# A change to a kernel

A Trainium2 kernel in Tile. Each change is traced through the code before it is run; then its result is given, and at the end why.

## The inputs

From the reference program:

~~~python
D_MODEL = 1024
BATCH = 1
SEQ = 2048
DEPTH = 1
N_META = 16
CHUNK = 64
N_PAD = CHUNK - N_META
DN_HEADS = 4
DN_DK = 128
DN_DV = 128
CONV_K = 4
GLA_HEADS = 4
GLA_DK = 64
GLA_DV = 128
GLA_RANK = 16
GLA_NORMALIZER = 16.0
D_FF = 4 * D_MODEL
EPS = 1e-6
DN_QK = DN_HEADS * DN_DK
DN_V = DN_HEADS * DN_DV
GLA_QK = GLA_HEADS * GLA_DK
GLA_V = GLA_HEADS * GLA_DV
MIX_WIDTH = DN_V + GLA_V
SPLITS = (DN_QK, DN_QK, DN_V, DN_V, DN_HEADS, DN_HEADS, GLA_QK, GLA_QK, GLA_V, GLA_V, GLA_RANK)
IN_WIDTH = DN_QK * 2 + DN_V * 2 + DN_HEADS * 2 + GLA_QK * 2 + GLA_V * 2 + GLA_RANK
kernel_name = "hymba_gdn_gla_hybrid"
_drawn_inputs = setup_inputs
def setup_inputs(seed: int = 0) -> dict:
    key = jax.random.key(seed)
    ks = jax.random.split(key, 20)
    f32 = jnp.float32
    x = jax.random.normal(ks[0], (BATCH, SEQ, D_MODEL), f32)
    meta_tokens = jax.random.normal(ks[1], (N_META, D_MODEL), f32)
    norm1_g = 1.0 + 0.02 * jax.random.normal(ks[2], (DEPTH, D_MODEL), f32)
    w_in = jax.random.normal(ks[3], (DEPTH, D_MODEL, IN_WIDTH), f32) * D_MODEL ** -0.5
    conv_w = jax.random.normal(ks[4], (DEPTH, CONV_K, 2 * DN_QK + DN_V), f32) * CONV_K ** -0.5
    a_log = jnp.log(jax.random.uniform(ks[5], (DEPTH, DN_HEADS), f32, 1.0, 16.0))
    dt = jnp.exp(jax.random.uniform(ks[6], (DEPTH, DN_HEADS), f32, math_log(0.001), math_log(0.1)))
    dt_bias = dt + jnp.log(-jnp.expm1(-dt))
    dn_norm_g = 1.0 + 0.02 * jax.random.normal(ks[7], (DEPTH, DN_DV), f32)
    gla_w2 = jax.random.normal(ks[8], (DEPTH, GLA_RANK, GLA_QK), f32) * GLA_RANK ** -0.5
    gla_b = 0.01 * jax.random.normal(ks[9], (DEPTH, GLA_QK), f32)
    gla_norm_g = 1.0 + 0.02 * jax.random.normal(ks[10], (DEPTH, GLA_DV), f32)
    w_out = jax.random.normal(ks[11], (DEPTH, MIX_WIDTH, D_MODEL), f32) * MIX_WIDTH ** -0.5
    norm2_g = 1.0 + 0.02 * jax.random.normal(ks[12], (DEPTH, D_MODEL), f32)
    w_up = jax.random.normal(ks[13], (DEPTH, D_MODEL, D_FF), f32) * D_MODEL ** -0.5
    w_down = jax.random.normal(ks[14], (DEPTH, D_FF, D_MODEL), f32) * D_FF ** -0.5
    final_norm_g = 1.0 + 0.02 * jax.random.normal(ks[15], (D_MODEL,), f32)
    return {"x": x, "meta_tokens": meta_tokens, "norm1_g": norm1_g, "w_in": w_in, "conv_w": conv_w,
            "a_log": a_log, "dt_bias": dt_bias, "dn_norm_g": dn_norm_g, "gla_w2": gla_w2, "gla_b": gla_b,
            "gla_norm_g": gla_norm_g, "w_out": w_out, "norm2_g": norm2_g, "w_up": w_up, "w_down": w_down,
            "final_norm_g": final_norm_g}
def setup_inputs(seed=0):
    import zlib
    import numpy as np
    out = dict(_drawn_inputs(seed))
    spreads = {}
    factors = {'dn_norm_g': 7.003,
     'gla_b': 8.0,
     'gla_norm_g': 6.291,
     'norm2_g': 3.431,
     'final_norm_g': 2.85}
    for name, (base, spread) in spreads.items():
        noise = np.random.default_rng([zlib.crc32(name.encode()), seed]).standard_normal(out[name].shape)
        drawn = base * np.exp(spread * noise) if base else spread * noise
        out[name] = __import__('jax').numpy.asarray(drawn.astype(out[name].dtype))
    for name, factor in factors.items():
        out[name] = (out[name] * factor).astype(out[name].dtype)
    return out
~~~

## The kernel

This version passes the check below. Parts that the changes do not touch are left out, as marked.

~~~python
from contextlib import ExitStack
import numpy as np
import concourse.bass as bass
import concourse.tile as tile
from concourse import mybir
from concourse._compat import with_exitstack
F32 = mybir.dt.float32
F32R = mybir.dt.float32r
I32 = mybir.dt.int32
AF = mybir.ActivationFunctionType
ALU = mybir.AluOpType
PSUM = bass.MemoryType.PSUM
DRAM = bass.MemoryType.DRAM
D = 1024
SEQ = 2048
NMETA = 16
EPS = 1e-6
TB = 512
NB = SEQ // TB
C = 128
NCH = SEQ // C
NK = D // 128
NTOK = 390
NEG = -1.0e30
HP = 300
SH = 2.0**-24
_x = (np.cos(np.pi * (np.arange(4000) + 0.5) / 4000) + 1) / 2
LOG1P = [
    float(c)
    for c in np.polynomial.Chebyshev.fit(_x, np.log1p(_x) / _x, 9, domain=[0, 1])
    .convert(kind=np.polynomial.Polynomial)
    .coef
]
@with_exitstack
def hybrid_kernel(ctx: ExitStack, tc: tile.TileContext, I: dict, out: bass.AP):
    nc = tc.nc
    V, A, G, T = nc.vector, nc.scalar, nc.gpsimd, nc.tensor
    cp = ctx.enter_context(tc.tile_pool(name="const", bufs=1))
    dp = ctx.enter_context(tc.tile_pool(name="scratch", bufs=1, space=DRAM))
    mmp = ctx.enter_context(tc.tile_pool(name="mmp", bufs=4, space=PSUM))
    wp = ctx.enter_context(tc.tile_pool(name="wts", bufs=2))
    wk = ctx.enter_context(tc.tile_pool(name="work", bufs=2))
    def const(name, shape, src=None, dt=F32):
        t = cp.tile(shape, dt, name=name)
        if src is not None:
            nc.sync.dma_start(out=t, in_=src)
        return t
    ident = const("ident", [128, 128])
    ones = const("ones", [128, 128])
    G.memset(ones, 1.0)
    def mm(name):
        return mmp.tile([128, 512], F32, name=name, tag="mm")
    def h4(t):
        return t.rearrange("p (h c) -> p h c", h=4)
    def t512(name):
        return wk.tile([128, 512], F32, name=name, tag="t512", bufs=4)
    def k4(name, q=wk):
        return q.tile([128, D], F32, name=name, tag="k4", bufs=4)
    def av(name, dt=F32, q=wk):
        return q.tile([128, TB + 4], dt, name=name, tag="av", bufs=8)
    def act(name, q=wk):
        hi = q.tile([128, TB], F32R, name=f"{name}h", tag="ah", bufs=8)
        lo = q.tile([128, TB], F32R, name=f"{name}l", tag="al", bufs=8)
        return hi, lo
    def rsqrt(pool, name, ss, p, n, scale, eps, r=None):
        u = pool.tile([128, n], F32, name=f"{name}_u", tag=f"rsu{n}")
        V.tensor_scalar(out=u[:p], in0=ss, scalar1=scale, scalar2=eps, op0=ALU.mult, op1=ALU.add)
        if r is None:
            r = pool.tile([128, n], F32, name=f"{name}_r", tag=f"rsr{n}")
        G.tensor_tensor(out=r[:p], in0=u[:p], in1=mhalf[:p, 0:n], op=ALU.pow)
        return r
    mhalf = const("mhalf", [128, 16])
    G.memset(mhalf, -0.5)
    def wchunk(src, n, q=wp, eng=V):
        raw = wp.tile([128, 2, 512], F32, name="wraw", tag="wr", bufs=3)
        nc.sync.dma_start(out=raw[:, :, 0:n], in_=src)
        hi = q.tile([128, 2, 512], F32R, name="whi", tag="wh")
        lo = q.tile([128, 2, 512], F32R, name="wlo", tag="wl")
        with tc.high_priority(offset=HP):
            A.copy(out=hi[:, :, 0:n], in_=raw[:, :, 0:n])
            eng.tensor_tensor(
                out=lo[:, :, 0:n], in0=raw[:, :, 0:n], in1=hi[:, :, 0:n].bitcast(F32), op=ALU.subtract
            )
        return raw, hi, lo
    def split(src, hi, lo, scale=None):
        if scale is None:
            A.copy(out=hi, in_=src)
            V.tensor_tensor(out=lo, in0=src, in1=hi.bitcast(F32), op=ALU.subtract)
        else:
            A.activation(out=hi, in_=src, func=AF.Copy, scale=scale)
            V.scalar_tensor_tensor(out=lo, in0=src, scalar=scale, in1=hi.bitcast(F32), op0=ALU.mult, op1=ALU.subtract)
    def mm3(o, a, b, first, last):
        (ah, al), (bh, bl) = a, b
        T.matmul(o, lhsT=ah, rhs=bh, start=first, stop=False)
        T.matmul(o, lhsT=ah, rhs=bl, start=False, stop=False)
        T.matmul(o, lhsT=al, rhs=bh, start=False, stop=last)
    qkv_d = [dp.tile([128, 12, TB], F32, name=f"qkv_d{b}") for b in range(NB)]
    gv_d = [dp.tile([4, 128, 512], F32, name=f"gv_d{b}") for b in range(NB)]
    gate_d = [dp.tile([4, 128, 1024], F32, name=f"gate_d{b}") for b in range(NB)]
    gla_d = [dp.tile([128, 6, TB], F32, name=f"gla_d{b}") for b in range(NB)]
    gcr_d = [dp.tile([16, 128], F32, name=f"gcr_d{b}") for b in range(NB)]
    gcm_d = dp.tile([4, NMETA], F32, name="gcm_d")
    mix_d = [dp.tile([128, 8, TB], F32, name=f"mix_d{b}") for b in range(NB)]
    scan = ctx.enter_context(ExitStack())
    bps = scan.enter_context(tc.tile_pool(name="bps", bufs=4, space=PSUM))
    bp = scan.enter_context(tc.tile_pool(name="scan", bufs=1))
    def ps(name):
        return bps.tile([128, 512], F32, name=name, tag="ps")
    tri = bp.tile([128, 128], F32, name="tri")
    madd = bp.tile([128, 128], F32, name="madd")
    mint = bp.tile([128, 128], I32, name="mint")
    beta = [bp.tile([128, 4, 4], F32, name=f"beta{b}") for b in range(NB)]
    gct = [bp.tile([128, 4, 4], F32, name=f"gct{b}") for b in range(NB)]
    beta_m = bp.tile([NMETA, 1, 4], F32, name="beta_m")
    gct_m = bp.tile([NMETA, 1, 4], F32, name="gct_m")
    S = bp.tile([128, 4, 128], F32, name="S")
    Sg = bp.tile([128, 4, 128], F32, name="Sg")
    G.memset(Sg, 0.0)
    kqv_m = bp.tile([128, 12, NMETA], F32, name="kqv_m")
    gla_m = bp.tile([128, 4, NMETA], F32, name="gla_m")
    gv_m = bp.tile([NMETA, 512], F32, name="gv_m")
    def phase_a(b, kc, late=None):
        convw, tails, g1, ealog, dtb, w2, gb, rmask = kc
        meta = b == 0
        def log1p(e, p, shape, tag):
            q = t512("l1p") if shape == [512] else wk.tile([128] + shape, F32, name="l1p", tag=tag)
            V.tensor_scalar(out=q[:p], in0=e, scalar1=LOG1P[-1], scalar2=None, op0=ALU.mult)
            for ck in LOG1P[-2::-1]:
                yield False
                V.scalar_tensor_tensor(out=q[:p], in0=q[:p], scalar=ck, in1=e, op0=ALU.add, op1=ALU.mult)
            return q
        hT = {}
        def normless(k):
            if k not in hT:
                xk = t512("xk")
                nc.sync.dma_start(out=xk, in_=I["xT"][b, k])
                hT[k] = act("h")
                split(xk, *hT[k], g1[:, k : k + 1])
            return hT[k]
        rt = wk.tile([128, 4], F32, name="rt", tag="rt")
        rb = wk.tile([128, 512], F32, name="rb", tag="rb", bufs=1)
        if meta:
            hm = wk.tile([128, NK, 32], F32, name="hm", tag="hm", bufs=1)
            G.memset(hm, 0.0)
            nc.sync.dma_start(out=hm[:, :, 0:NMETA], in_=I["metaT"])
            V.tensor_tensor(
                out=hm[:, :, 0:NMETA], in0=hm[:, :, 0:NMETA], in1=g1.unsqueeze(2).broadcast_to([128, NK, NMETA]), op=ALU.mult
            )
            eq = wk.tile([128, 2, NMETA], F32, name="eq", tag="eq", bufs=1)
        def stats():
            if late is not None:
                late(0)
            ss = wk.tile([128, 4], F32, name="ss", tag="ss")
            for t in range(4):
                xt = k4("xt")
                r0 = b * TB + t * 128
                nc.sync.dma_start(out=xt, in_=I["x"][r0 : r0 + 128, :])
                A.activation(out=xt, in_=xt, func=AF.Square, accum_out=ss[:, t : t + 1])
            rsqrt(wk, "n1", ss, 128, 4, 1.0 / D, EPS, rt)
            pb = mm("rstd_bc")
            for t in range(4):
                dg = wk.tile([128, 128], F32, name="dg", tag="dg")
                G.tensor_scalar(out=dg, in0=ident, scalar1=rt[:, t : t + 1], scalar2=None, op0=ALU.mult)
                T.matmul(pb[:, t * 128 : (t + 1) * 128], lhsT=ones, rhs=dg, start=True, stop=True)
            A.copy(out=rb, in_=pb)
            if meta:
                xm = k4("xm")
                G.memset(xm, 0.0)
                for q in range(4):
                    nc.sync.dma_start(out=xm[32 * q : 32 * q + NMETA, :], in_=I["meta"])
                ssm = wk.tile([128, 1], F32, name="ssm", tag="ssm", bufs=1)
                A.activation(out=xm, in_=xm, func=AF.Square, accum_out=ssm)
                rm = rsqrt(wk, "n1m", ssm, 128, 1, 1.0 / D, EPS)
                for half in range(2):
                    c0 = 64 * half
                    V.tensor_tensor(
                        out=eq[:, half, :], in0=ident[:, c0 : c0 + NMETA], in1=ident[:, c0 + 32 : c0 + 32 + NMETA], op=ALU.add
                    )
                V.tensor_scalar(out=eq, in0=eq, scalar1=rm, scalar2=None, op0=ALU.mult)
        stages = []
        def step(between):
            for job in list(stages):
                if between or not job[1]:
                    job[1] = next(job[0], None)
                    if job[1] is None:
                        stages.remove(job)
        def group(src, n, chan, evac, on_done, meta_n=0, on_meta=None, mid=None):
            banks = [mm("pa") for _ in range(4)]
            pm = ps("pmeta") if meta_n else None
            mh = meta_n // 2
            for kk in range(4):
                raw, wh, wl = wchunk(src[kk], n, eng=G if kk in (1, 2) else V)
                for j in range(4):
                    for k2 in range(2):
                        k = 2 * kk + k2
                        js = slice(j * 128, (j + 1) * 128)
                        h = normless(k)
                        w = (wh[:, k2, 0:n], wl[:, k2, 0:n])
                        if chan:
                            mm3(banks[j], [x[:, js] for x in w], h, k == 0, k == NK - 1)
                        else:
                            mm3(banks[j][:, 0:n], [x[:, js] for x in h], w, k == 0, k == NK - 1)
                step(False)
                for q in range(4 if meta_n else 0):
                    half, k2 = divmod(q, 2)
                    T.matmul(
                        pm[32 * q : 32 * q + 32, 0:mh],
                        lhsT=hm[:, 2 * kk + k2, :],
                        rhs=raw[:, k2, half * mh : (half + 1) * mh],
                        start=kk == 0,
                        stop=kk == 3,
                    )
            if mid is not None:
                mid()
            if meta_n:
                sb = k4("msb")
                V.tensor_copy(out=sb[:, 0:mh], in_=pm[:, 0:mh])
                po = ps("pmeta2")
                if chan:
                    for j in range(4):
                        c0 = j % 2 * 128
                        T.matmul(
                            po[:, j * NMETA : (j + 1) * NMETA], lhsT=sb[:, c0 : c0 + 128], rhs=eq[:, j // 2, :], start=True, stop=True
                        )
                else:
                    for half in range(2):
                        T.matmul(po[0:NMETA, half * mh : (half + 1) * mh], lhsT=eq[:, half, :], rhs=sb[:, 0:mh], start=True, stop=True)
                on_meta(po)
            st = [evac(j, banks[j]) for j in range(4)]
            step(True)
            for j in range(4):
                on_done(j, st[j])
        def scalars(sm, p, nt, bt, gc, gcr):
            w = [128, nt, 4]
            def tl(name):
                return wk.tile(w, F32, name=name, tag="sm4", bufs=8)
# ... lines 237 to 246 left out
            V.tensor_scalar(out=g[:p], in0=g[:p], scalar1=-1.0, scalar2=None, op0=ALU.mult)
            yield True
            pg = mm("pgc")
            n = nt * 4
            T.matmul(pg[:p, 0:n], lhsT=tri[:p, :p], rhs=g[:p].rearrange("p a b -> p (a b)"), start=True, stop=True)
            V.tensor_copy(out=gc[:p].rearrange("p a b -> p (a b)"), in_=pg[:p, 0:n])
            yield True
            pr = mm("pgr")
            T.transpose(pr[0:n, 0:p], gc[:p].rearrange("p a b -> p (a b)"), ident[:p, :p])
            row = wk.tile([16, 128], F32, name="gcrow", tag="gcrow", bufs=1)
            V.tensor_copy(out=row[0:n, 0:p], in_=pr[0:n, 0:p])
            nc.sync.dma_start(out=gcr, in_=row[0:n, 0:p])
        def gla_decay(sm, p, nt, dst, done=None):
            n = nt * p
            yield True
            pt = mm("pglr")
            for t in range(nt):
                T.transpose(pt[0:16, t * 128 : t * 128 + p], sm[:p, t, 8:24], ident[:p, :p])
            glrT = k4("glrT")[0:16]
            A.copy(out=glrT[:, 0:n], in_=pt[0:16, 0:n])
            for j in range(2):
                yield True
                px = mm("pgla")
                T.matmul(px[:, 0:n], lhsT=w2[:, j * 128 : (j + 1) * 128], rhs=glrT[:, 0:n], start=True, stop=True)
                x = t512("glx")
                V.tensor_scalar(out=x[:, 0:n], in0=px[:, 0:n], scalar1=gb[:, j : j + 1], scalar2=None, op0=ALU.add)
                e = t512("gle")
                A.activation(out=e[:, 0:n], in_=x[:, 0:n], func=AF.Abs)
                A.activation(out=e[:, 0:n], in_=e[:, 0:n], func=AF.Exp, scale=-1.0)
                l = yield from log1p(e[:, 0:n], 128, [512] if n == 512 else [n], f"l1p_{n}")
                V.scalar_tensor_tensor(out=x[:, 0:n], in0=x[:, 0:n], scalar=0.0, in1=l[:, 0:n], op0=ALU.min, op1=ALU.subtract)
                V.tensor_tensor_scan(out=dst[j], data0=rmask[:, 0:n], data1=x[:, 0:n], initial=0.0, op0=ALU.mult, op1=ALU.add)
            if done is not None:
                done()
        sm = wk.tile([128, 4, 24], F32, name="sm", tag="sm")
        def evac_tok(t, pt):
            st = av("tok")
            A.activation(out=st[:, 0:NTOK], in_=pt[:, 0:NTOK], func=AF.Copy, scale=rt[:, t : t + 1])
            return st
        def gate_piece(y, t, c0, n):
            th = t512("gth")
            A.activation(out=th[:, 0:n], in_=y, func=AF.Tanh, scale=0.5)
            V.scalar_tensor_tensor(out=th[:, 0:n], in0=th[:, 0:n], scalar=1.0, in1=y, op0=ALU.add, op1=ALU.mult)
            nc.sync.dma_start(out=gate_d[b][t][:, c0 : c0 + n], in_=th[:, 0:n])
        def done_t0(t, st):
            V.tensor_copy(out=sm[:, t, :], in_=st[:, 0:24])
            nc.sync.dma_start(out=gv_d[b][t][:, 0:366], in_=st[:, 24:NTOK])
        def decays():
            bb = k4("bb").rearrange("p (j c) -> p j c", j=2)
            jobs = [
                scalars(sm, 128, 4, beta[b], gct[b], gcr_d[b]),
                gla_decay(sm, 128, 4, [bb[:, 0, :], bb[:, 1, :]], lambda: nc.sync.dma_start(out=gla_d[b][:, 4:6, :], in_=bb)),
            ]
            if meta:
                jobs.append(scalars(smm, NMETA, 1, beta_m, gct_m, gcm_d))
                jobs.append(gla_decay(smm, NMETA, 1, [gla_m[:, 2, :], gla_m[:, 3, :]]))
            stages.extend([g, next(g)] for g in jobs)
        def done_t1(t, st):
            nc.sync.dma_start(out=gv_d[b][t][:, 366:512], in_=st[:, 0:146])
            gate_piece(st[:, 146:NTOK], t, 0, 244)
        def meta_t0(pm):
            V.tensor_copy(out=smm[:NMETA, 0, :], in_=pm[:NMETA, 0:24])
            V.tensor_copy(out=gv_m[:, 0:366], in_=pm[:NMETA, 24:390])
        def meta_t1(pm):
            V.tensor_copy(out=gv_m[:, 366:512], in_=pm[:NMETA, 0:146])
        def evac_g(j, pt):
            st = av("gqk")
            V.scalar_tensor_tensor(out=st[:, 0:TB], in0=pt, scalar=0.125 if j < 2 else 1.0, in1=rb, op0=ALU.mult, op1=ALU.mult)
            return st
        def done_g(j, st):
            nc.sync.dma_start(out=gla_d[b][:, j, :], in_=st[:, 0:TB])
        def meta_g(pm):
            V.tensor_copy(out=gla_m[:, 0:2, :], in_=pm[:, 2 * NMETA : 4 * NMETA].rearrange("p (a b) -> p a b", a=2))
        def conv_group(i):
            def meta_c(pm):
                V.tensor_copy(
                    out=raw_m[:, 4 * i : 4 * i + 4, 3:], in_=pm[:, 0 : 4 * NMETA].rearrange("p (a b) -> p a b", a=4)
                )
                V.tensor_copy(out=tails[:, 4 * i : 4 * i + 4, :], in_=raw_m[:, 4 * i : 4 * i + 4, NMETA:])
                y = wk.tile([128, 4, NMETA], F32, name="ym", tag="ym")
                z = wk.tile([128, 4, NMETA], F32, name="zm", tag="zm")
                for q in range(4):
                    o = y if q == 0 else z
                    V.tensor_tensor(
                        out=o,
                        in0=raw_m[:, 4 * i : 4 * i + 4, q : q + NMETA],
                        in1=convw[:, 4 * i : 4 * i + 4, q : q + 1].broadcast_to([128, 4, NMETA]),
                        op=ALU.mult,
                    )
                    if q:
                        V.tensor_tensor(out=y, in0=y, in1=z, op=ALU.add)
                A.activation(out=z, in_=y, func=AF.Tanh, scale=0.5)
                V.scalar_tensor_tensor(
                    out=kqv_m[:, 4 * i : 4 * i + 4, :], in0=z, scalar=1.0, in1=y, op0=ALU.add, op1=ALU.mult
                )
            def evac_c(j, pt):
                raw = av("craw")
                V.tensor_tensor(out=raw[:, 3 : TB + 3], in0=pt, in1=rb, op=ALU.mult)
                return raw
            def done_c(j, raw):
                m = 4 * i + j
                V.tensor_copy(out=raw[:, 0:3], in_=tails[:, m, :])
                V.tensor_copy(out=tails[:, m, :], in_=raw[:, TB : TB + 3])
                y = t512("cy")
                A.activation(out=y, in_=raw[:, 0:TB], func=AF.Copy, scale=convw[:, m, 0:1])
                for q in range(1, 4):
                    V.scalar_tensor_tensor(
                        out=y, in0=raw[:, q : q + TB], scalar=convw[:, m, q : q + 1], in1=y, op0=ALU.mult, op1=ALU.add
                    )
                th = t512("cth")
                A.activation(out=th, in_=y, func=AF.Tanh, scale=0.5)
                V.scalar_tensor_tensor(out=y, in0=th, scalar=1.0, in1=y, op0=ALU.add, op1=ALU.mult)
                nc.sync.dma_start(out=qkv_d[b][:, m, :], in_=y)
            group(I["wch"][i], 512, True, evac_c, done_c, 512 if meta else 0, meta_c)
        if meta:
            smm = wk.tile([128, 1, 24], F32, name="smm", tag="smm", bufs=1)
            raw_m = wk.tile([128, 12, NMETA + 3], F32, name="raw_m", tag="raw_m", bufs=1)
            G.memset(raw_m, 0.0)
        group(I["wtk"][0], NTOK, False, evac_tok, done_t0, NTOK if meta else 0, meta_t0, stats)
        if late is not None:
            late(1)
        decays()
        for i in range(3):
            conv_group(i)
        if late is not None:
            late(2)
        group(I["wch"][3], 512, True, evac_g, done_g, 512 if meta else 0, meta_g)
        group(I["wtk"][1], NTOK, False, evac_tok, done_t1, 146 if meta else 0, meta_t1)
        group(I["wtk"][2], NTOK, False, evac_tok, lambda t, st: gate_piece(st[:, 0:NTOK], t, 244, NTOK))
        group(I["wtk"][3], NTOK, False, evac_tok, lambda t, st: gate_piece(st[:, 0:NTOK], t, 634, NTOK))
        assert not stages
    def b2k(name, tag, bufs, dt=F32):
        return bp.tile([128, 4, 128], dt, name=name, tag=tag, bufs=bufs)
    ATs = [bp.tile([128, 4, 128], F32, name=f"AT{i}") for i in range(1)]
    V4s = [bp.tile([128, 4, 128], F32, name=f"V4{i}") for i in range(2)]
    for t in ATs + V4s:
        G.memset(t, 0.0)
    def bc4(a, n, p=128):
        return a.unsqueeze(2).broadcast_to([p, 4, n])
    def dn_pre(c):
        p = C if c is not None else NMETA
        r = {}
        gcb = b2k("gcb", "gcb", 2)
        if c is not None:
            b, t = divmod(c, 4)
            kqv = bp.tile([128, 12, 128], F32, name="kqv", tag="kqv", bufs=2)
# ... lines 393 to 402 left out
        ss = bp.tile([128, 8], F32, name="ss8", tag="ss8", bufs=2)
        sq = b2k("sq", "tmp", 6)
# ... lines 405 to 416 left out
        nkh = bp.tile([128, 4], F32, name="nkh", tag="nkh", bufs=2)
        V.tensor_scalar(out=nkh[:p], in0=ss[:p, 0:4], scalar1=0.5, scalar2=2 * EPS, op0=ALU.mult, op1=ALU.add)
        V.tensor_tensor(out=nkh[:p], in0=nkh[:p], in1=rk[:p, 0:4], op=ALU.mult)
        brk2 = bp.tile([128, 4], F32, name="brk2", tag="brk2", bufs=3)
        V.tensor_tensor(out=brk2[:p], in0=rk[:p, 0:4], in1=rk[:p, 0:4], op=ALU.mult)
        V.tensor_tensor(out=brk2[:p], in0=brk2[:p], in1=bt[:p], op=ALU.mult)
        nbrk2 = bp.tile([128, 4], F32, name="nbrk2", tag="nbrk2", bufs=2)
        V.tensor_scalar(out=nbrk2[:p], in0=brk2[:p], scalar1=-1.0, scalar2=None, op0=ALU.mult)
        if c is not None:
            rq = bp.tile([128, 4], F32, name="rq", tag="rq", bufs=3)
            V.tensor_scalar(out=rq, in0=rk[:, 4:8], scalar1=float(128**-0.5), scalar2=None, op0=ALU.mult)
            r["rq"] = rq
        ngc = bp.tile([128, 4], F32, name="ngc", tag="ngc", bufs=2)
        V.tensor_scalar(out=ngc[:p], in0=gc[:p], scalar1=-1.0, scalar2=None, op0=ALU.mult)
        egd = bp.tile([128, 4], F32, name="egd", tag="egd", bufs=2)
        V.tensor_tensor(out=egd[:p], in0=gcb[:p, :, p - 1], in1=ngc[:p], op=ALU.add)
        A.activation(out=egd[:p], in_=egd[:p], func=AF.Exp)
        kdt = b2k("kdt", "kdt", 2)
        V.tensor_tensor(out=kdt[:p], in0=h4(pk)[:p], in1=bc4(egd[:p], 128, p), op=ALU.mult)
# ... lines 436 to 439 left out
        V.tensor_tensor(out=nkv[:p], in0=h4(pv)[:p], in1=bc4(nkh[:p], 128, p), op=ALU.mult)
# ... lines 441 to 449 left out
        U = b2k("U", "U", 2)
# ... lines 451 to 463 left out
    def dn_inverse(rs, vts):
        meta = rs[0]["c"] is None
        nq = 1 if meta else 4
        w = NMETA if meta else 32
        L = 4 * nq * len(rs)
        name = "m" if meta else str(rs[0]["c"])
        d1 = dp.tile([L, w, w], F32, name=f"inv_u{name}")
        d2 = dp.tile([L, w, w], F32, name=f"inv_v{name}")
# ... lines 472 to 476 left out
        v = bp.tile([32, 1024], F32, name="inv_v", tag="inv_v", bufs=1)
        tm = bp.tile([32, 256], F32, name="inv_t", tag="inv_t", bufs=1)
# ... lines 479 to 536 left out
    def post(po, scale, gate, mix):
        sq = b2k("sq", "tmp", 6)
        ms = bp.tile([128, 4], F32, name="ms", tag="ms", bufs=2)
# ... lines 540 to 552 left out
        p, c, kqv, gcb, brk2, vt = r["p"], r["c"], r["kqv"], r["gcb"], r["brk2"], r["V"]
        rr = r["nkv"]
        egc = b2k("egc", "tmp", 6)
        A.activation(out=egc[:, :, 0:p], in_=gcb[:, :, 0:p], func=AF.Exp)
# ... lines 557 to 565 left out
        py = ps("py")
# ... lines 567 to 569 left out
        V.tensor_tensor(out=vs[:p], in0=h4(py)[:p], in1=bc4(brk2[:p], 128, p), op=ALU.mult)
# ... lines 571 to 587 left out
    NRM = 1.0 / 16.0
    def gla_meta():
        n = NMETA
        kd = bp.tile([128, 2, 192], F32, name="kd", tag="kd", bufs=1)
        bv = gla_m[:, 2:4, :]
        V.tensor_tensor(out=kd[:, :, 0:n], in0=bv[:, :, n - 1 : n].broadcast_to([128, 2, n]), in1=bv, op=ALU.subtract)
        A.activation(out=kd[:, :, 0:n], in_=kd[:, :, 0:n], func=AF.Exp, scale=NRM)
        V.tensor_tensor(out=kd[:, :, 0:n], in0=kd[:, :, 0:n], in1=gla_m[:, 0:2, :], op=ALU.mult)
        pt = ps("pkd")
        for j in range(2):
            T.transpose(pt[:n, j * 128 : (j + 1) * 128], kd[:, j, 0:n], ident)
        kdt = bp.tile([128, 2, 128], F32, name="gkdt", tag="gkdt", bufs=1)
        A.copy(out=kdt[:n], in_=pt[:n, 0:256].rearrange("p (a b) -> p a b", a=2))
# ... lines 601 to 613 left out
    def gla(c, gate, mix):
        b, t = divmod(c, 4)
        gl = bp.tile([128, 6, 128], F32, name="gl", tag="gl", bufs=1)
        nc.sync.dma_start(out=gl, in_=gla_d[b][:, :, t * 128 : (t + 1) * 128])
        gv = bp.tile([128, 512], F32, name="gv", tag="gv", bufs=1)
        nc.sync.dma_start(out=gv, in_=gv_d[b][t])
        def c64(x):
            return x.rearrange("p j (n c) -> p j n c", c=64)
        def t1k(name):
            return bp.tile([128, 2, 128], F32, name=name, tag="g1k", bufs=4)
# ... lines 624 to 626 left out
        V.tensor_tensor(out=c64(dq), in0=b4, in1=b4[:, :, :, 32:33].broadcast_to([128, 2, 2, 64]), op=ALU.subtract)
        qi = bp.tile([128, 2, 128], F32, name="qi", tag="qi", bufs=1)
        ki = bp.tile([128, 2, 128], F32, name="ki", tag="ki", bufs=1)
        A.activation(out=qi, in_=dq, func=AF.Exp, scale=NRM)
        A.activation(out=ki, in_=dq, func=AF.Exp, scale=-NRM)
        V.tensor_tensor(out=qi, in0=qi, in1=gl[:, 0:2, :], op=ALU.mult)
        V.tensor_tensor(out=ki, in0=ki, in1=gl[:, 2:4, :], op=ALU.mult)
        eb = t1k("eb")
        A.activation(out=eb, in_=bv, func=AF.Exp, scale=NRM)
        dl = t1k("dl")
        V.tensor_tensor(out=c64(dl), in0=b4[:, :, :, 63:64].broadcast_to([128, 2, 2, 64]), in1=b4, op=ALU.subtract)
        A.activation(out=dl, in_=dl, func=AF.Exp, scale=NRM)
        qg = bp.tile([128, 2, 192], F32, name="gqg", tag="gqg", bufs=1)
        kd = bp.tile([128, 2, 192], F32, name="kd", tag="kd", bufs=1)
# ... lines 641 to 643 left out
        ga = bp.tile([128, 2], F32, name="gall", tag="gall", bufs=2)
        V.tensor_tensor(out=ga, in0=eb[:, :, 63], in1=eb[:, :, 127], op=ALU.mult)
# ... lines 646 to 648 left out
        at = ATs[0]
# ... lines 650 to 668 left out
        pt = ps("pkd")
        for j in range(2):
            T.transpose(pt[:, j * 128 : (j + 1) * 128], kd[:, j, 64:192], ident)
        kdt = bp.tile([128, 2, 128], F32, name="gkdt", tag="gkdt", bufs=1)
        A.copy(out=kdt, in_=pt[:, 0:256].rearrange("p (a b) -> p a b", a=2))
# ... lines 674 to 699 left out
    def scan_meta():
        r = dn_pre(None)
        dn_inverse([r], [V4s[0]])
        dn_rec(r, None, None, True)
        gla_meta()
    late_mix = []
    after = []
    def run_after():
        while after:
            after.pop(0)()
    def flush_mix(keep=0):
        while len(late_mix) > keep:
            c, i, mix = late_mix.pop(0)
            b, t = divmod(c, 4)
            pm = ps("pmix")
            for h in range(4):
                T.transpose(h4(pm)[:, h, :], mix[:, h, :], ident)
            mt = b2k("mixt", "tmp", 6)
            A.copy(out=mt, in_=h4(pm))
            nc.sync.dma_start(out=mix_d[b][:, 4 * i : 4 * i + 4, t * 128 : (t + 1) * 128], in_=mt)
    def scan_pair(c0):
        rs = [dn_pre(c0), dn_pre(c0 + 1)]
        run_after()
        flush_mix()
        dn_inverse(rs, V4s)
        for r in rs:
            c = r["c"]
            b, t = divmod(c, 4)
            for i in (1, 0):
# ... lines 729 to 738 left out
                late_mix.append((c, i, mix))
        if c0 + 2 == NCH:
            flush_mix()
    def phase_c(b0, pools, bank, kc, tail=None):
        g2, fg, gain = kc
        nh = len(pools)
        acc, xp = [], []
        for i, q in enumerate(pools):
            pairs = [k4("acc", q).rearrange("p (k t) -> p k t", k=2) for _ in range(4)]
            for j, t in enumerate(pairs):
                nc.sync.dma_start(out=t, in_=I["xT"][b0 + i, 2 * j : 2 * j + 2].rearrange("k p t -> p k t"))
            xp.append(pairs)
            acc.append([pairs[k // 2][:, k % 2, :] for k in range(NK)])
        mx = [[] for _ in pools]
        for i, q in enumerate(pools):
            for k in range(NK):
                m = tail.tile([128, 512], F32, name="mixk", tag="mixk", bufs=4) if tail else t512("mixk")
                nc.sync.dma_start(out=m, in_=mix_d[b0 + i][:, k, :])
                o = act("mx", q)
                split(m, *o, gain[:, k // 4 : k // 4 + 1])
                mx[i].append(o)
        def products(chunks, mov):
            banks = [[bank("pc") for _ in pools] for _ in range(4)]
            last = len(chunks) - 1
            for c, src in enumerate(chunks):
                _, wh, wl = wchunk(src, 512)
                for j in range(4):
                    js = slice(j * 128, (j + 1) * 128)
                    for i in range(nh):
                        for k2 in range(2):
                            w = (wh[:, k2, js], wl[:, k2, js])
                            mm3(banks[j][i], w, mov[i][2 * c + k2], c == 0 and k2 == 0, c == last and k2 == 1)
            return banks
        def square_sum(tot, x, first, eng=G):
            if first:
                A.activation(out=tot, in_=x, func=AF.Square)
                return
            sq = t512("sqk")[:, 0 : x.shape[-1]]
            A.activation(out=sq, in_=x, func=AF.Square)
            eng.tensor_tensor(out=tot, in0=tot, in1=sq, op=ALU.add)
        h2 = [[] for _ in pools]
        tot = [q.tile([128, 512], F32, name="tot", tag="tot", bufs=1) for q in pools]
        for half in range(2):
            banks = products([I["wo"][half, kk] for kk in range(4)], mx)
            for j in range(4):
                k = 4 * half + j
                for i, q in enumerate(pools):
                    x = acc[i][k]
                    V.tensor_tensor(out=x, in0=x, in1=banks[j][i], op=ALU.add)
                    o = act("h2", q)
                    split(x, *o, g2[:, k : k + 1])
                    h2[i].append(o)
                    square_sum(tot[i], x, k == 0)
        vb = []
        def norm():
            for i, q in enumerate(pools):
                pv = bank("pv")
                T.matmul(pv, lhsT=ones, rhs=tot[i], start=True, stop=True)
                v = q.tile([128, 512], F32, name="vb", tag="rb", bufs=1)
                vb.append(v)
                V.tensor_scalar(out=v, in0=pv, scalar1=SH / D, scalar2=SH * EPS, op0=ALU.mult, op1=ALU.add)
                for k in range(NK):
                    G.tensor_tensor(out=acc[i][k], in0=acc[i][k], in1=v, op=ALU.mult)
                V.scalar_tensor_tensor(out=tot[i], in0=v, scalar=EPS * D / 128, in1=v, op0=ALU.mult, op1=ALU.mult)
        def finish(i, c0, n, more=()):
            cs = slice(c0, c0 + n)
            nt = n // 128
            terms = [tot[i][:, cs], *more]
            pf = [bank("pf") for _ in range(nt if more else 1)]
            u = wk.tile([128, 4], F32, name="n3_u", tag="rsu4")
            for x in terms:
                for t in range(nt):
                    o = pf[t][:, 0:1] if more else pf[0][:, t : t + 1]
                    T.matmul(o, lhsT=x[:, t * 128 : (t + 1) * 128], rhs=ones[:, 0:1], start=x is terms[0], stop=x is terms[-1])
            f = wk.tile([128, 4], F32, name="n3_r", tag="rsr4")
            w = 1 if more else nt
# ... lines 815 to 819 left out
            for t in range(nt):
                dg = wk.tile([128, 128], F32, name="dg", tag="dg")
# ... lines 822 to 840 left out
        for g in range(8):
# ... lines 842 to 888 left out
            with tc.high_priority(offset=HP):
                for _ in late:
                    pass
        if tail is None:
            after.append(lambda: [None for i in range(nh) for _ in finish(i, 0, TB)])
    def small(name, shape, src=None):
        t = wk.tile(shape, F32, name=name, bufs=1)
        if src is not None:
            nc.sync.dma_start(out=t, in_=src)
        return t
    g1 = small("g1", [128, NK], I["g1"])
    ealog = small("ealog", [128, 4])
    dtb = small("dtb", [128, 4])
    w2 = small("w2", [16, 256])
    gb = small("gb", [128, 2])
    convw = small("convw", [128, 12, 4])
    tails = small("tails", [128, 12, 3])
    rmask = small("rmask", [128, 512])
    g2 = small("g2", [128, NK])
    gain = small("gain", [128, 2])
    fg = small("fg", [128, NK])
    def late_consts(part):
        if part == 0:
            nc.sync.dma_start(out=ident, in_=I["ident"])
        elif part == 1:
            for t, k in ((tri, "tri"), (convw, "convw"), (w2, "w2"), (gb, "gb")):
                nc.sync.dma_start(out=t, in_=I[k])
            for t, k in ((ealog, "alog"), (dtb, "dtb"), (rmask, "rmask")):
                nc.sync.dma_start(out=t, in_=I[k].broadcast_to(list(t.shape)))
            A.activation(out=ealog, in_=ealog, func=AF.Exp)
        else:
            for t, k in ((madd, "madd"), (mint, "mint"), (g2, "g2"), (gain, "gain"), (fg, "fg")):
# ... lines 921 to 941 left out
    with tc.tile_pool(name="work2", bufs=2) as wk2, tc.tile_pool(name="mm2", bufs=4, space=PSUM) as mmp2:
        turn = [0]
        def bank(name):
            turn[0] ^= 1
            return mm(name) if turn[0] else mmp2.tile([128, 512], F32, name=name, tag="mm")
# ... lines 947 to 951 left out
    def tiles(w, groups):
        n = w.shape[1] // groups
        return c(w.reshape(-1, 2, 128, n, groups).transpose(3, 0, 2, 1, 4))
# ... lines 955 to 963 left out
        "wtk": tiles(np.concatenate([sm, glr, gv, dz, gr], axis=1), NTOK),
# ... lines 965 to 983 left out
def build(arrays):
    import concourse.bacc as bacc
    nc = bacc.Bacc("TRN2", target_bir_lowering=False, num_devices=1)
    ins = {
        k: nc.dram_tensor(f"in_{k}_dram", v.shape, mybir.dt.from_np(v.dtype), kind="ExternalInput").ap()
        for k, v in arrays.items()
    }
    out = nc.dram_tensor("out_0_dram", (D, SEQ), F32, kind="ExternalOutput").ap()
    with tile.TileContext(nc, schedule_with_timeline_sim=True) as tc:
        hybrid_kernel(tc, ins, out)
    return nc
def kernel(**inputs):
    from concourse.bass_utils import run_bass_kernel_spmd
    arrays = _layout(inputs)
    nc = build(arrays)
    r = run_bass_kernel_spmd(nc, [{f"in_{k}_dram": v for k, v in arrays.items()}], core_ids=[0])
    return np.ascontiguousarray(r.results[0]["out_0_dram"].reshape(D, SEQ).T).reshape(1, SEQ, D)
~~~

## The check

Each version is built for the chip and then run in the instruction-level simulator with its race detector on. The run must end, and the outputs must be finite and agree with the reference within bounds. A version can fail by a data race, a semaphore race, a deadlock, NaN or inf, wrong values, a read of memory that it has not written, or a refusal by the build. The simulator fills memory that was never written with NaN and refuses most reads of bytes that still belong to an earlier tile. Tile gives a tile its slot at its first write; tiles of one tag take their slots in the order in which the code first writes them, while other ready work may be reordered; a deadlock over slots is found when the kernel is built. The race detector takes semaphore waits and drains, with what follows from them, as order. Queue order serves between TensorE's matmuls and transposes, except in the row-tile case below; on another engine it does not order a compute instruction's write after an earlier compute instruction's read, whatever the distance. It also counts as data races, when nothing orders them, two engines on one PSUM bank and 32-partition quadrant, reads included; two matmuls from different row tiles of one tiling mode into one bank and quadrant; and two Pool instructions in which different Q7 cores both read or both write the same 16 partitions, the cores being counted from each operand's start partition. A wait on an engine's compute instruction covers its earlier compute instructions. Most reads of SBUF or PSUM bytes last written under another tensor's name are refused, padding included.

## Change 1, to the kernel above

~~~diff
--- before.py
+++ after.py
@@ -31,6 +31,12 @@
     .convert(kind=np.polynomial.Polynomial)
     .coef
 ]
+_roots = np.roots(LOG1P[::-1])
+LR = float(_roots[np.abs(_roots.imag) < 1e-9].real[0])
+LA = [float(-z.real) for z in _roots if z.imag > 1e-9]
+LB = [float(z.imag**2) for z in _roots if z.imag > 1e-9]
+LC = LOG1P[-1]
+assert len(LA) == 4 and LC < 0
 @with_exitstack
 def hybrid_kernel(ctx: ExitStack, tc: tile.TileContext, I: dict, out: bass.AP):
     nc = tc.nc
@@ -71,6 +77,10 @@
         return r
     mhalf = const("mhalf", [128, 16])
     G.memset(mhalf, -0.5)
+    lsc = [(-LC) ** 0.5, 1.0, 1.0, 1.0]
+    lbias = const("lbias", [128, 4])
+    for i in range(4):
+        G.memset(lbias[:, i : i + 1], lsc[i] * LA[i])
     def wchunk(src, n, q=wp, eng=V):
         raw = wp.tile([128, 2, 512], F32, name="wraw", tag="wr", bufs=3)
         nc.sync.dma_start(out=raw[:, :, 0:n], in_=src)
@@ -119,26 +129,47 @@
     kqv_m = bp.tile([128, 12, NMETA], F32, name="kqv_m")
     gla_m = bp.tile([128, 4, NMETA], F32, name="gla_m")
     gv_m = bp.tile([NMETA, 512], F32, name="gv_m")
+    norms = {}
+    def stats(b):
+        rt = wk.tile([128, 4], F32, name="rt", tag="rt")
+        rb = wk.tile([128, 512], F32, name="rb", tag="rb")
+        ss = wk.tile([128, 4], F32, name="ss", tag="ss")
+        for t in range(4):
+            xt = k4("xt")
+            r0 = b * TB + t * 128
+            nc.sync.dma_start(out=xt, in_=I["x"][r0 : r0 + 128, :])
+            A.activation(out=xt, in_=xt, func=AF.Square, accum_out=ss[:, t : t + 1])
+        rsqrt(wk, "n1", ss, 128, 4, 1.0 / D, EPS, rt)
+        pb = mm("rstd_bc")
+        for t in range(4):
+            dg = wk.tile([128, 128], F32, name="dg", tag="dg")
+            G.tensor_scalar(out=dg, in0=ident, scalar1=rt[:, t : t + 1], scalar2=None, op0=ALU.mult)
+            T.matmul(pb[:, t * 128 : (t + 1) * 128], lhsT=ones, rhs=dg, start=True, stop=True)
+        A.copy(out=rb, in_=pb)
+        norms[b] = rt, rb
     def phase_a(b, kc, late=None):
         convw, tails, g1, ealog, dtb, w2, gb, rmask = kc
         meta = b == 0
+        told, tnew = tails[b % 2], tails[(b + 1) % 2]
         def log1p(e, p, shape, tag):
-            q = t512("l1p") if shape == [512] else wk.tile([128] + shape, F32, name="l1p", tag=tag)
+            q = wk.tile([128] + shape, F32, name="l1p", tag=tag)
             V.tensor_scalar(out=q[:p], in0=e, scalar1=LOG1P[-1], scalar2=None, op0=ALU.mult)
             for ck in LOG1P[-2::-1]:
                 yield False
                 V.scalar_tensor_tensor(out=q[:p], in0=q[:p], scalar=ck, in1=e, op0=ALU.add, op1=ALU.mult)
             return q
         hT = {}
-        def normless(k):
+        def moving(k):
             if k not in hT:
                 xk = t512("xk")
                 nc.sync.dma_start(out=xk, in_=I["xT"][b, k])
                 hT[k] = act("h")
-                split(xk, *hT[k], g1[:, k : k + 1])
+                if meta:
+                    split(xk, *hT[k], g1[:, k : k + 1])
+                else:
+                    V.scalar_tensor_tensor(out=xk, in0=xk, scalar=g1[:, k : k + 1], in1=norms[b][1], op0=ALU.mult, op1=ALU.mult)
+                    split(xk, *hT[k])
             return hT[k]
-        rt = wk.tile([128, 4], F32, name="rt", tag="rt")
-        rb = wk.tile([128, 512], F32, name="rb", tag="rb", bufs=1)
         if meta:
             hm = wk.tile([128, NK, 32], F32, name="hm", tag="hm", bufs=1)
             G.memset(hm, 0.0)
@@ -147,36 +178,22 @@
                 out=hm[:, :, 0:NMETA], in0=hm[:, :, 0:NMETA], in1=g1.unsqueeze(2).broadcast_to([128, NK, NMETA]), op=ALU.mult
             )
             eq = wk.tile([128, 2, NMETA], F32, name="eq", tag="eq", bufs=1)
-        def stats():
-            if late is not None:
-                late(0)
-            ss = wk.tile([128, 4], F32, name="ss", tag="ss")
-            for t in range(4):
-                xt = k4("xt")
-                r0 = b * TB + t * 128
-                nc.sync.dma_start(out=xt, in_=I["x"][r0 : r0 + 128, :])
-                A.activation(out=xt, in_=xt, func=AF.Square, accum_out=ss[:, t : t + 1])
-            rsqrt(wk, "n1", ss, 128, 4, 1.0 / D, EPS, rt)
-            pb = mm("rstd_bc")
-            for t in range(4):
-                dg = wk.tile([128, 128], F32, name="dg", tag="dg")
-                G.tensor_scalar(out=dg, in0=ident, scalar1=rt[:, t : t + 1], scalar2=None, op0=ALU.mult)
-                T.matmul(pb[:, t * 128 : (t + 1) * 128], lhsT=ones, rhs=dg, start=True, stop=True)
-            A.copy(out=rb, in_=pb)
-            if meta:
-                xm = k4("xm")
-                G.memset(xm, 0.0)
-                for q in range(4):
-                    nc.sync.dma_start(out=xm[32 * q : 32 * q + NMETA, :], in_=I["meta"])
-                ssm = wk.tile([128, 1], F32, name="ssm", tag="ssm", bufs=1)
-                A.activation(out=xm, in_=xm, func=AF.Square, accum_out=ssm)
-                rm = rsqrt(wk, "n1m", ssm, 128, 1, 1.0 / D, EPS)
-                for half in range(2):
-                    c0 = 64 * half
-                    V.tensor_tensor(
-                        out=eq[:, half, :], in0=ident[:, c0 : c0 + NMETA], in1=ident[:, c0 + 32 : c0 + 32 + NMETA], op=ALU.add
-                    )
-                V.tensor_scalar(out=eq, in0=eq, scalar1=rm, scalar2=None, op0=ALU.mult)
+        def first_stats():
+            late(0)
+            stats(0)
+            xm = k4("xm")
+            G.memset(xm, 0.0)
+            for q in range(4):
+                nc.sync.dma_start(out=xm[32 * q : 32 * q + NMETA, :], in_=I["meta"])
+            ssm = wk.tile([128, 1], F32, name="ssm", tag="ssm", bufs=1)
+            A.activation(out=xm, in_=xm, func=AF.Square, accum_out=ssm)
+            rm = rsqrt(wk, "n1m", ssm, 128, 1, 1.0 / D, EPS)
+            for half in range(2):
+                c0 = 64 * half
+                V.tensor_tensor(
+                    out=eq[:, half, :], in0=ident[:, c0 : c0 + NMETA], in1=ident[:, c0 + 32 : c0 + 32 + NMETA], op=ALU.add
+                )
+            V.tensor_scalar(out=eq, in0=eq, scalar1=rm, scalar2=None, op0=ALU.mult)
         stages = []
         def step(between):
             for job in list(stages):
@@ -194,7 +211,7 @@
                     for k2 in range(2):
                         k = 2 * kk + k2
                         js = slice(j * 128, (j + 1) * 128)
-                        h = normless(k)
+                        h = moving(k)
                         w = (wh[:, k2, 0:n], wl[:, k2, 0:n])
                         if chan:
                             mm3(banks[j], [x[:, js] for x in w], h, k == 0, k == NK - 1)
@@ -268,20 +285,28 @@
                 yield True
                 px = mm("pgla")
                 T.matmul(px[:, 0:n], lhsT=w2[:, j * 128 : (j + 1) * 128], rhs=glrT[:, 0:n], start=True, stop=True)
-                x = t512("glx")
-                V.tensor_scalar(out=x[:, 0:n], in0=px[:, 0:n], scalar1=gb[:, j : j + 1], scalar2=None, op0=ALU.add)
-                e = t512("gle")
-                A.activation(out=e[:, 0:n], in_=x[:, 0:n], func=AF.Abs)
-                A.activation(out=e[:, 0:n], in_=e[:, 0:n], func=AF.Exp, scale=-1.0)
-                l = yield from log1p(e[:, 0:n], 128, [512] if n == 512 else [n], f"l1p_{n}")
-                V.scalar_tensor_tensor(out=x[:, 0:n], in0=x[:, 0:n], scalar=0.0, in1=l[:, 0:n], op0=ALU.min, op1=ALU.subtract)
-                V.tensor_tensor_scan(out=dst[j], data0=rmask[:, 0:n], data1=x[:, 0:n], initial=0.0, op0=ALU.mult, op1=ALU.add)
+                x = dst[j]
+                V.tensor_scalar(out=x, in0=px[:, 0:n], scalar1=gb[:, j : j + 1], scalar2=None, op0=ALU.add)
+                e, y = t512("gle")[:, 0:n], t512("gly")[:, 0:n]
+                A.activation(out=e, in_=x, func=AF.Abs)
+                A.activation(out=e, in_=e, func=AF.Exp, scale=-1.0)
+                V.scalar_tensor_tensor(out=y, in0=e, scalar=-LR, in1=e, op0=ALU.add, op1=ALU.mult)
+                for i in range(4):
+                    yield False
+                    sq = t512("gls")[:, 0:n]
+                    A.activation(out=sq, in_=e, func=AF.Square, scale=lsc[i], bias=lbias[:, i : i + 1])
+                    V.scalar_tensor_tensor(out=y, in0=sq, scalar=lsc[i] ** 2 * LB[i], in1=y, op0=ALU.add, op1=ALU.mult)
+                V.scalar_tensor_tensor(out=y, in0=x, scalar=0.0, in1=y, op0=ALU.min, op1=ALU.add)
+                V.tensor_tensor_scan(out=x, data0=rmask[:, 0:n], data1=y, initial=0.0, op0=ALU.mult, op1=ALU.add)
             if done is not None:
                 done()
         sm = wk.tile([128, 4, 24], F32, name="sm", tag="sm")
         def evac_tok(t, pt):
             st = av("tok")
-            A.activation(out=st[:, 0:NTOK], in_=pt[:, 0:NTOK], func=AF.Copy, scale=rt[:, t : t + 1])
+            if meta:
+                A.activation(out=st[:, 0:NTOK], in_=pt[:, 0:NTOK], func=AF.Copy, scale=norms[0][0][:, t : t + 1])
+            else:
+                A.copy(out=st[:, 0:NTOK], in_=pt[:, 0:NTOK])
             return st
         def gate_piece(y, t, c0, n):
             th = t512("gth")
@@ -311,7 +336,11 @@
             V.tensor_copy(out=gv_m[:, 366:512], in_=pm[:NMETA, 0:146])
         def evac_g(j, pt):
             st = av("gqk")
-            V.scalar_tensor_tensor(out=st[:, 0:TB], in0=pt, scalar=0.125 if j < 2 else 1.0, in1=rb, op0=ALU.mult, op1=ALU.mult)
+            scale = 0.125 if j < 2 else 1.0
+            if meta:
+                V.scalar_tensor_tensor(out=st[:, 0:TB], in0=pt, scalar=scale, in1=norms[0][1], op0=ALU.mult, op1=ALU.mult)
+            else:
+                A.activation(out=st[:, 0:TB], in_=pt, func=AF.Copy, scale=scale)
             return st
         def done_g(j, st):
             nc.sync.dma_start(out=gla_d[b][:, j, :], in_=st[:, 0:TB])
@@ -322,7 +351,7 @@
                 V.tensor_copy(
                     out=raw_m[:, 4 * i : 4 * i + 4, 3:], in_=pm[:, 0 : 4 * NMETA].rearrange("p (a b) -> p a b", a=4)
                 )
-                V.tensor_copy(out=tails[:, 4 * i : 4 * i + 4, :], in_=raw_m[:, 4 * i : 4 * i + 4, NMETA:])
+                V.tensor_copy(out=told[:, 4 * i : 4 * i + 4, :], in_=raw_m[:, 4 * i : 4 * i + 4, NMETA:])
                 y = wk.tile([128, 4, NMETA], F32, name="ym", tag="ym")
                 z = wk.tile([128, 4, NMETA], F32, name="zm", tag="zm")
                 for q in range(4):
@@ -341,12 +370,16 @@
                 )
             def evac_c(j, pt):
                 raw = av("craw")
-                V.tensor_tensor(out=raw[:, 3 : TB + 3], in0=pt, in1=rb, op=ALU.mult)
+                if meta:
+                    V.tensor_tensor(out=raw[:, 3 : TB + 3], in0=pt, in1=norms[0][1], op=ALU.mult)
+                else:
+                    A.copy(out=raw[:, 3 : TB + 3], in_=pt)
                 return raw
             def done_c(j, raw):
                 m = 4 * i + j
-                V.tensor_copy(out=raw[:, 0:3], in_=tails[:, m, :])
-                V.tensor_copy(out=tails[:, m, :], in_=raw[:, TB : TB + 3])
+                G.tensor_copy(out=raw[:, 0:3], in_=told[:, m, :])
+                if b + 1 < NB:
+                    G.tensor_copy(out=tnew[:, m, :], in_=raw[:, TB : TB + 3])
                 y = t512("cy")
                 A.activation(out=y, in_=raw[:, 0:TB], func=AF.Copy, scale=convw[:, m, 0:1])
                 for q in range(1, 4):
@@ -362,7 +395,7 @@
             smm = wk.tile([128, 1, 24], F32, name="smm", tag="smm", bufs=1)
             raw_m = wk.tile([128, 12, NMETA + 3], F32, name="raw_m", tag="raw_m", bufs=1)
             G.memset(raw_m, 0.0)
-        group(I["wtk"][0], NTOK, False, evac_tok, done_t0, NTOK if meta else 0, meta_t0, stats)
+        group(I["wtk"][0], NTOK, False, evac_tok, done_t0, NTOK if meta else 0, meta_t0, first_stats if meta else None)
         if late is not None:
             late(1)
         decays()
@@ -371,6 +404,8 @@
         if late is not None:
             late(2)
         group(I["wch"][3], 512, True, evac_g, done_g, 512 if meta else 0, meta_g)
+        if b + 1 < NB:
+            stats(b + 1)
         group(I["wtk"][1], NTOK, False, evac_tok, done_t1, 146 if meta else 0, meta_t1)
         group(I["wtk"][2], NTOK, False, evac_tok, lambda t, st: gate_piece(st[:, 0:NTOK], t, 244, NTOK))
         group(I["wtk"][3], NTOK, False, evac_tok, lambda t, st: gate_piece(st[:, 0:NTOK], t, 634, NTOK))
@@ -752,7 +787,7 @@
         mx = [[] for _ in pools]
         for i, q in enumerate(pools):
             for k in range(NK):
-                m = tail.tile([128, 512], F32, name="mixk", tag="mixk", bufs=4) if tail else t512("mixk")
+                m = tail.tile([128, 512], F32, name="mixk", tag="mixk", bufs=3) if tail else t512("mixk")
                 nc.sync.dma_start(out=m, in_=mix_d[b0 + i][:, k, :])
                 o = act("mx", q)
                 split(m, *o, gain[:, k // 4 : k // 4 + 1])
@@ -794,7 +829,7 @@
             for i, q in enumerate(pools):
                 pv = bank("pv")
                 T.matmul(pv, lhsT=ones, rhs=tot[i], start=True, stop=True)
-                v = q.tile([128, 512], F32, name="vb", tag="rb", bufs=1)
+                v = q.tile([128, 512], F32, name="vb", tag="rb", bufs=2 if q is wk else 1)
                 vb.append(v)
                 V.tensor_scalar(out=v, in0=pv, scalar1=SH / D, scalar2=SH * EPS, op0=ALU.mult, op1=ALU.add)
                 for k in range(NK):
@@ -902,7 +937,7 @@
     w2 = small("w2", [16, 256])
     gb = small("gb", [128, 2])
     convw = small("convw", [128, 12, 4])
-    tails = small("tails", [128, 12, 3])
+    tails = [small(f"tails{i}", [128, 12, 3]) for i in range(2)]
     rmask = small("rmask", [128, 512])
     g2 = small("g2", [128, NK])
     gain = small("gain", [128, 2])
~~~

### Trace

1. The hunks, in diff order.
- Module level: `LR`, `LA`, `LB`, `LC` are the roots and leading coefficient of `LOG1P`.
- `lsc` and `lbias` [128,4] are added in the const pool, written by Pool memsets.
- `stats(b)` moves out of `phase_a` and fills `norms`; tag `rb` goes from 1 slot to 2.
- `phase_a`: `told`/`tnew` come from two `tails`; `log1p` always uses its own tag; `moving` folds the norm into the input for b > 0; `first_stats` serves block 0.
- `gla_decay`: `x` now lives in `dst[j]`; `gle`, `gly` and four `gls` take tag `t512`.
- `evac_tok`, `evac_g`, `evac_c` scale only when `meta`, otherwise ScalarE copies.
- `done_c`: two small copies move to Pool.
- `stats(b + 1)` runs after the third-indexed channel group.
- `phase_c`: `mixk` goes from 4 slots to 3; `vb` takes 2 slots in `wk`.

2. Algebra of the root form. The old code forms l = e·P(e), with degree 9. The new `y = (e - LR)*e` is multiplied four times by `lsc²·((e + LA)² + LB)`. Only `lsc[0]²` = -LC is not 1, so y = -e·P(e) = -l. Then `op0=ALU.min, op1=ALU.add` gives min(x,0) - l, as before. The factors of each conjugate pair are (e - Re)² + Im², matching `LA = -real` and `LB = imag**2`. The assertion requires four pairs and a negative LC; the odd coefficients of log1p(x)/x are negative, which agrees. Four rounded factors cost a few ulp. The values are sound.

3. `lbias` before its first read: four memsets write columns 0..3, and the ACTIVATE reads a [128,1] pointer operand, which the Trainium skill's ScalarE page allows for the bias. Every column is written under its own name.

4. `norms` order. For b = 0, `first_stats` runs as `mid`, before `evac`, so `norms[0]` exists. For b > 0, `stats(b + 1)` in the previous block ran before `moving` reads `norms[b][1]`. Does `pb` starve on tag `mm` in block 0, being the fifth tile after four banks? `evac_tok` needs only `rt`, not `rb`, so bank 0 is released by `A.activation(out=st[:, 0:NTOK], in_=pt...` without `pb`. Closed.

5. Scale consistency. For b > 0 the input columns already carry rstd, so the plain copies in the three evacuations are right; block 0 keeps the old scaling. Two `rb` slots let the rb of block b+1 exist beside that of block b.

6. Tails. Block 0: `meta_c` writes `told` = tails[0], `done_c` reads it on Pool and writes tails[1]. Block 1 reads tails[1] and writes tails[0]. Block 3 skips the write. Every read has a producer under that name, SBUF only, so Pool is legal. Both the copy into `raw[:, 0:3]` and the later ScalarE read are tracked tile accesses.

7. Slots of `t512`: `return wk.tile([128, 512], F32, name=name, tag="t512", bufs=4)`. Four slots, unchanged. The chain now allocates inside its loop: `sq = t512("gls")[:, 0:n]`. Question: how many `t512` tiles are held while it waits for one?

8. Run of the jobs in block 0. `decays()` is called after the first group and, with `meta`, queues two `gla_decay` jobs, for `sm` (n = 512) and `smm` (n = 16). `next(g)` stops both at the first `yield True`.
- conv_group(0): `step(False)` skips both. Its closing `step(True)` emits the transposes and `glrT`, and both stop at the `yield True` of j = 0.
- conv_group(1): `step(False)` skips them again. Its closing `step(True)` advances `sm`: `px`, `x`, `gle`, `gly`, then `yield False` at i = 0. The same call advances `smm`: `px`, `x`, `gle`, `gly`, `yield False`.
- The slice `[:, 0:n]` does not shrink the tile; the `smm` pair also takes two whole `t512` slots.

So the four consecutive `t512` first writes are gle(sm), gly(sm), gle(smm), gly(smm): 4 of 4 slots.

9. What comes next in first-write order? After `step(True)`, `done_c` runs for j = 0 of conv_group(1): `y = t512("cy")`, then `t512("cth")`. cy is the fifth tile and needs one of the four to be released. Later, in conv_group(2), `step(False)` emits gls(sm, 0).

10. When are the four released?
- gle(sm) is read by the Square at i = 0..3, so its last reader is the Square at i = 3, which writes a `gls` tile.
- gly(sm) is used until `data1=y` of the scan, after all four `gls` tiles.
- gle(smm) and gly(smm): the same for the second job.

Every release needs `gls` tiles, `gls` needs a slot, and it also stands behind cy in tag order. cy waits for a release; a release waits for `gls`. The circle is closed. Even leaving cy aside, the first gls finds all four slots held by tiles whose last readers come after it.

11. Could reordering break it? First writes of one tag follow code order, so no gls(sm) can precede gle(smm) or gly(smm). The `scalars` lines are left out in part; anything they do cannot free these four tiles. Earlier holders (`xk`, conv_group(0)'s cy and cth) free their slots normally, which only lets the four in.

12. Why did the previous version get through? It held glx, gle, l1p for `sm` and glx, gle for `smm`: five tiles, so the fifth had to wait. But the `sm` polynomial ran wholly inside l1p with no further `t512`, finished, and released its slots. The meta job's l1p had its own tag. The count agrees with the passing code, and the new in-loop allocation is the difference.

13. Later blocks queue one decay job: two held slots, two rotating, no circle. The remaining items: `rb` gains 2 KiB and `tails` a little in `wk`, while `mixk` gives back 2 KiB in the tail; the space total cannot be formed from the printed lines.

14. Weighing. The slot cycle in block 0's conv_group(1) holds on every schedule and would be found when the kernel is built. No race or value fault outranks it. The forecast is a deadlock over tag `t512`.

Verdict before the run: it deadlocks (chance of passing: 4 in 100).

### Result

The version deadlocked.

~~~text
DeadlockException: Deadlock detected!
Tile cy_891 (needed by I-892, InstActivation from kernel.py::384) is waiting for a slot of tag 't512' of pool 'work' (bufs=4); all of that tag's slots are held by gle_873, gle_884, gly_874, gly_885.
Tile gqk_1384 (needed by I-1385, InstTensorScalarPtr from kernel.py::341) is waiting for a slot of tag 'av' of pool 'work' (bufs=8); all of that tag's slots are held by craw_1122, craw_1124, craw_1126, craw_1128, craw_859, craw_861, craw_863, craw_865.
Tile wraw_1637 (needed by I-1638, InstDMACopy from kernel.py::86) is waiting for a slot of tag 'wr' of pool 'wts' (bufs=3); all of that tag's slots are held by wraw_1501, wraw_1535, wraw_1607.
Tile whi_1503 (needed by I-1505, InstTensorCopy from kernel.py::90) is waiting for a slot of tag 'wh' of pool 'wts' (bufs=2); all of that tag's slots are held by whi_1435, whi_1469.
Tile ngc_4122 (needed by I-4123, InstTensorScalarPtr from kernel.py::465) is waiting for a slot of tag 'ngc' (without tag= or offset=, a tile's tag is its name) of pool 'scan' (bufs=2); all of that tag's slots are held by ngc_3489, ngc_3565.
Tile gcb_4083 (needed by I-4086, InstDMACopy from kernel.py::429) is waiting for a slot of tag 'gcb' (without tag= or offset=, a tile's tag is its name) of pool 'scan' (bufs=2); all of that tag's slots are held by gcb_3450, gcb_3526.
Tile rstd_bc_1414 (needed by I-1417, InstMatmult from kernel.py::147) is waiting for a slot of tag 'mm' of pool 'mmp' (bufs=4); all of that tag's slots are held by pa_1206, pa_1207, pa_1208, pa_1209.
Tile dg_1421 (needed by I-1422, InstTensorScalarPtr from kernel.py::146) is waiting for a slot of tag 'dg' (without tag= or offset=, a tile's tag is its name) of pool 'work' (bufs=2); all of that tag's slots are held by dg_1415, dg_1418.
If the tiles on a line above must be live at the same time, raise bufs= for their tag or give some of them another tag.
  line 1033, in kernel: nc = build(arrays)
[cut]
~~~

## Trying a fix

Steps 7 to 10 found this fault. Pool `work` has `bufs=4` for `t512`, and `gle_873`, `gly_874`, `gle_884`, `gly_885` are those two jobs' pairs. `cy_891` is the fifth tile, and each holder still needs a later `gls`. The 16-column job must stop taking whole `t512` slots.

~~~diff
--- before.py
+++ after.py
@@ -286,7 +286,11 @@
                 px = mm("pgla")
                 T.matmul(px[:, 0:n], lhsT=w2[:, j * 128 : (j + 1) * 128], rhs=glrT[:, 0:n], start=True, stop=True)
+                def part(name):
+                    if n == 512:
+                        return t512(name)
+                    return wk.tile([128, n], F32, name=name, tag="glm", bufs=3)
                 x = dst[j]
                 V.tensor_scalar(out=x, in0=px[:, 0:n], scalar1=gb[:, j : j + 1], scalar2=None, op0=ALU.add)
-                e, y = t512("gle")[:, 0:n], t512("gly")[:, 0:n]
+                e, y = part("gle"), part("gly")
                 A.activation(out=e, in_=x, func=AF.Abs)
                 A.activation(out=e, in_=e, func=AF.Exp, scale=-1.0)
@@ -294,5 +298,5 @@
                 for i in range(4):
                     yield False
-                    sq = t512("gls")[:, 0:n]
+                    sq = part("gls")
                     A.activation(out=sq, in_=e, func=AF.Square, scale=lsc[i], bias=lbias[:, i : i + 1])
                     V.scalar_tensor_tensor(out=y, in0=sq, scalar=lsc[i] ** 2 * LB[i], in1=y, op0=ALU.add, op1=ALU.mult)
~~~

The `sm` job holds two `t512` slots, and `cy`, `cth` and its `gls` tiles rotate through the other two. The `smm` job holds two of three `glm` slots and rotates `gls` through the third. The waits on `av`, `mm` and `wr` likely follow from the first. The new tag takes 192 bytes per partition, partly offset by the unused `l1p_16`. Risks are the SBUF total, with `rb` grown by 2 KiB, and a hidden slot cycle in left-out lines. Chance of passing: 72 in 100.

The patched version was refused by the build.

~~~text
ValueError: Not enough space for pool "work2" with 90.25 kb per partition, max_allocated=0 in MemoryType.SB. There was 90.125 kb per partition left
  Pool allocated at kernel.py:981
  line 1037, in kernel: nc = build(arrays)
  line 1032, in build: hybrid_kernel(tc, ins, out)
~~~

### A second try, on top of the first

The run shows the deadlock gone and the first patch short on space, which the slot cycle had hidden. Pool `work2` needs 90.25 kb per partition and 90.125 kb is left, so 0.125 kb, 128 bytes, is missing. The first patch's tag `glm` holds three tiles of 16 fp32 values: 3 × 64 = 192 bytes in `work`, which stays open beside `work2`. Without it 64 bytes would be over. A repair has to free at least 128 bytes and keep the three `glm` slots, since two are held while `gls` takes the third. `zm` is [128, 4, NMETA] fp32, 256 bytes, in a pool of `bufs=2`. It is made once per `meta_c`, and its last reader there is the write of `kqv_m`, before the next group's. One slot serves and frees 256 bytes.

~~~diff
--- before.py
+++ after.py
@@ -358,5 +358,5 @@
                 V.tensor_copy(out=told[:, 4 * i : 4 * i + 4, :], in_=raw_m[:, 4 * i : 4 * i + 4, NMETA:])
                 y = wk.tile([128, 4, NMETA], F32, name="ym", tag="ym")
-                z = wk.tile([128, 4, NMETA], F32, name="zm", tag="zm")
+                z = wk.tile([128, 4, NMETA], F32, name="zm", tag="zm", bufs=1)
                 for q in range(4):
                     o = y if q == 0 else z
~~~

The 256 bytes freed cover the missing 128 and leave 128 over. The single `zm` slot adds no circle: each tile's readers are the adds, the Tanh in place and the last `scalar_tensor_tensor`, none of which waits for a later `zm`. The earlier refusal came before the tail pool was scheduled, so a cycle there, with `mixk` at 3 slots, or a value or race fault may still show. The printed uses give no sign of one. Chance of passing: 84 in 100.

The patched version passed the check.

The pass confirms that the slot cycle and the 128-byte shortage are gone from the build, and that the simulator finds no other fault; the patched version was not run on a chip. The patch cures the fault and keeps the whole change. It gives up the second `zm` slot, so one group's `zm` must be finished before the next group's is written. The second forecast's "the Tanh in place" is false: `A.activation(out=z, in_=y, func=AF.Tanh, scale=0.5)` reads `y` and writes `z`. Its claims that the refused run shows the deadlock gone, and that the slot cycle had hidden the shortage, do not hold either. The refusal was raised inside `hybrid_kernel`, while the instructions are scheduled only on leaving `TileContext`, so only the last run shows the cycle gone. The first patch's own 192 bytes made the shortage. The first forecast's "partly offset by the unused `l1p_16`" is wrong for that patch: change 1 had already dropped that tag, so the patch added all 192 bytes.

## Why change 1 failed

The rule is from the section on the check: first writes of a tag follow code order, and a deadlock over slots is found at build. Before the change the 512-wide polynomial took no further `t512` tile once `l1p` was written, so that pass of its job could finish and release its slots.

The space fault has another rule: a pool must fit in what the open pools leave per partition. Tags that take their own slots add their whole size, whatever the order of use.

On a chip. The build stops while the instructions are being ordered, so no program exists and nothing reaches a chip.

The trace in hindsight. The trace's forecast was right. Steps 1 and 5 are wrong in one side point: for b > 0 `evac_g` is not a plain copy, since its ACTIVATE still scales by 0.125 for j < 2; the values stay right. Step 1 also puts `lsc` in the const pool, though it is a Python list. The forecast rests on neither. Steps 8 to 10 decided it, by running the generators by hand through conv_group(0) and conv_group(1).

Step 12's older count also holds: glx, gle, l1p and then glx, gle make five, with the 512-wide polynomial needing no further `t512`. Step 11 touched the left-out `scalars` lines but did not rest on them.

Step 13 left the space total open, and it was tight: by the refusal's figures, 192 bytes of new tiles against 128 missing left the version of the trace 64 bytes to spare. The pass settles, for the simulator, the doubts closed in steps 2 to 6.

To carry over. When a generator-style job gains a tile allocation inside its loop, count the same-tag tiles that all interleaved jobs hold across a yield, whole tiles however narrow the slice. If they fill `bufs` and their release needs one more tile of that tag, the build deadlocks. A new tag that cures this costs its slots in bytes, and a deadlock message tells nothing of the space left.
